# A change to a kernel

A Trainium2 kernel in raw Bass. Each change is traced through the code before it is run; then its result is given, and at the end why.

## The inputs

From the reference program:

~~~python
D_MODEL = 1024
BATCH = 1
SEQ = 1024
DEPTH = 1
D_MIX = D_MODEL
SSM_WIDTH = D_MIX // 2
SSM_GROUP = 16
SSM_GROUPS = SSM_WIDTH // SSM_GROUP
SSM_STATE = 64
MLA_HEADS = 4
QK_NOPE = 128
QK_ROPE = 64
QK_DIM = QK_NOPE + QK_ROPE
V_HEAD = 128
MLA_WIDTH = MLA_HEADS * V_HEAD
Q_LORA = 256
KV_LORA = 128
PLE_DIM = 256
ROPE_THETA = 10000.0
Q_BLOCK = 128
LN_EPS = 1e-5
RMS_EPS = 1e-6
DT_MIN = 1e-3
DT_MAX = 1e-1
MAX_POS_OFFSET = 4096
DEEPNORM_ALPHA = (2 * DEPTH) ** 0.25
DEEPNORM_BETA = (8 * DEPTH) ** -0.25
IN_SPLITS = (SSM_WIDTH, SSM_WIDTH, Q_LORA, KV_LORA, QK_ROPE, MLA_WIDTH)
D_IN = sum(IN_SPLITS)
IN_SPLIT_POINTS = tuple(int(v) for v in np.cumsum(IN_SPLITS)[:-1])
GRID_W = 64
HEAD_DIM = 64
N_HEADS_DIL = 8
N_HEADS_NA = 8
WIDTH_DIL = N_HEADS_DIL * HEAD_DIM
WIDTH_NA = N_HEADS_NA * HEAD_DIM
DIL_PATTERNS = ((128, 1), (512, 4), (2048, 16))
QUERY_BLOCK = 64
NA_ROWS_MAX = 8
NA_COLS = 16
T5_BUCKETS = 32
T5_MAX_DISTANCE = 1024
D_FF = 2816
CONV_WIDTH = 3
def setup_inputs(seed=0):
    out = dict(first_inputs(seed))
    for name, value in second_inputs(seed + 1).items():
        if name != "x":
            out[name + "_2"] = value
    return out
def setup_inputs(seed=0):
    import zlib
    import numpy as np
    out = dict(_drawn_inputs(seed))
    spreads = {}
    factors = {'a_re': 64.0,
     'a_im': 64.0,
     'log_dt': 64.0,
     'b_re': 64.0,
     'b_im': 64.0,
     'c_re': 64.0,
     'c_im': 64.0,
     'b_glu': 8.0,
     'q_norm_g': 8.0,
     'kv_norm_g': 8.0,
     'g_mix_2': 8.0,
     'g_ffn_2': 3.758,
     'conv_b_2': 8.0,
     'g_final_2': 2.704}
    for name, (base, spread) in spreads.items():
        noise = np.random.default_rng([zlib.crc32(name.encode()), seed]).standard_normal(out[name].shape)
        drawn = base * np.exp(spread * noise) if base else spread * noise
        out[name] = __import__('jax').numpy.asarray(drawn.astype(out[name].dtype))
    for name, factor in factors.items():
        out[name] = (out[name] * factor).astype(out[name].dtype)
    return out
~~~

## The kernel

This version passes the check below. Parts that the changes do not touch are left out, as marked.

~~~python
import math
from contextlib import ExitStack
import numpy as np
import concourse.bass as bass
from concourse import mybir
F32 = mybir.dt.float32
I32 = mybir.dt.int32
F32R = mybir.dt.float32r
ALU = mybir.AluOpType
ACT = mybir.ActivationFunctionType
P = 128
SEQ = 1024
# ... lines 13 to 15 left out
PAGE = 1024
# ... lines 17 to 21 left out
GROUPS, GC, STATE = 32, 16, 64
PAIRS = GROUPS // 2
STEP = P // GC
CHUNKS = SEQ // STEP
# ... lines 26 to 48 left out
def program(nc, t, out):
    with ExitStack() as ctx:
        sems = {}
        def S(name):
            name = ONE_COUNT.get(name, (name, 0))[0]
            if name not in sems:
                sems[name] = ctx.enter_context(nc.semaphore(name))
            return sems[name]
# ... lines 57 to 59 left out
        back = ctx.enter_context(nc.sbuf_tensor("back", [P, (PAGES - FRONT) * PAGE], F32))
        pages_at = nc.sbuf_base - PAGES * PAGE * 4
        def cols(a, b, parts=P):
            if b <= FRONT * PAGE:
                return front[0:parts, a:b]
            return back[0:parts, a - FRONT * PAGE:b - FRONT * PAGE]
        def rounded_pages(name, a, n):
            return [nc.alloc_sbuf_tensor_at(f"{name}_{k}", [P, PAGE], F32R, offset=pages_at + at * PAGE * 4)[:, :]
                    for k, at in enumerate(range(a, a + n) if isinstance(a, int) else a)]
        ps = ctx.enter_context(nc.psum_tensor("ps", [P, 8, BANK], F32))
        def sb(name, cols, dt=F32):
            return ctx.enter_context(nc.sbuf_tensor(f"sb_{name}", [P, cols], dt))
        def page(a, n=1, off=0):
            return cols(a * PAGE + off, (a + n) * PAGE + off)
# ... lines 74 to 78 left out
        ident = sb("ident", P)
# ... lines 80 to 85 left out
        small = sb("small", 24 * PAIRS)
        ptab = sb("ptab", 2 * PAIRS * 9)
        dsk = sb("dsk", GROUPS)
# ... lines 89 to 101 left out
        SS = page(12, 4).rearrange("p (i q n) -> p i q n", i=2, q=PAIRS)
        YF = pages(12, 4)
        GS = pages(16, 4)
        WB = page(20, 4).rearrange("p (i q n) -> p i q n", i=2, q=PAIRS)
# ... lines 106 to 109 left out
        UU = page(28, 4).rearrange("p (g n) -> p g n", g=GROUPS)
        TMPA = page(28, 2)
        TMPB = page(30, 2)
        PW = page(32, 4).rearrange("p (q i n) -> p q i n", q=PAIRS, i=2)
        TM = page(36, 4).rearrange("p (g n) -> p g n", g=GROUPS)
        GSB = TM[0:GC]
        CP = cols(40 * PAGE, 40 * PAGE + 2 * PAIRS * 144).rearrange("p (i q n) -> p i q n", i=2, q=PAIRS)
        _e0 = 40 * PAGE + 2 * PAIRS * 144
        EE = cols(_e0, _e0 + 2 * PAIRS * CHUNKS).rearrange("p (i q n) -> p i q n", i=2, q=PAIRS)
        _bc = 48 * PAGE + 512
        BC = cols(_bc, _bc + 4 * 256).rearrange("p (i q c) -> p i q c", i=4, q=PAIRS)
        KB = cols(_bc + 1024, _bc + 1024 + 512).rearrange("p (i q c) -> p i q c", i=2, q=PAIRS)
        QNH, QNL = rounded_pages("q_high", 28, 4), rounded_pages("q_low", 4, 4)
        KNH, KNL = rounded_pages("k_high", 36, 4), rounded_pages("k_low", 8, 4)
        QRS = rounded_pages("q_rot_parts", 32, 4)
        KRH, KRL = rounded_pages("k_rot_high", 44, 1)[0], rounded_pages("k_rot_low", 46, 1)[0]
# ... lines 126 to 132 left out
        def sm(x):
            return small[:, x * PAIRS:(x + 1) * PAIRS]
# ... lines 135 to 137 left out
        x_dram = nc.dram_tensor("ssm_in_by_feature", (512, SEQ), F32, kind="Internal").ap()
# ... lines 139 to 143 left out
        DV = cols(12 * PAGE, 12 * PAGE + 19 * BANK).rearrange("p (s d) -> p s d", s=19)
# ... lines 145 to 148 left out
        NSC = [cols(32 * PAGE + 768 * k, 32 * PAGE + 768 * (k + 1)) for k in range(2)]
        NP = [cols(32 * PAGE + 768 * k, 32 * PAGE + 768 * (k + 1)) for k in range(2, 5)]
        _pt = 36 * PAGE
        NPT = [[cols(_pt + 768 * k + 384 * i, _pt + 768 * k + 384 * (i + 1)) for i in range(2)] for k in range(2)]
        NB = cols(38 * PAGE, 41 * PAGE).rearrange("p (b i v r c) -> p b i v r c", b=2, i=2, v=2, r=16)
        COLM = cols(41 * PAGE, 41 * PAGE + 24)
        VTR = pages(16, 4)
        MRG, GT = pages(20, FT), pages(38, 2)
        U2_G, P1_G, U3_G, S2_G = (cols(40 * PAGE + BANK * k, 40 * PAGE + BANK * (k + 1)) for k in range(4))
# ... lines 158 to 160 left out
        U2_, P1_, U3_, S2_ = (cols(26 * PAGE + BANK * k, 26 * PAGE + BANK * (k + 1)) for k in range(4))
        TEMPS_4 = (page(38), page(39), page(16))
        TEMPS_5 = (page(39), page(40), page(41))
        HV, HV2, H4 = pages(24, FT), pages(20, FT), pages(16, 4)
        X3, X4 = pages(12, FT), pages(4, FT)
        H_ALL = [nc.alloc_sbuf_tensor_at(n, [P, FT * PAGE], F32R, offset=pages_at + a * PAGE * 4)[:, :]
                 .rearrange("p (k t) -> p k t", k=FT) for n, a in (("h_high", 4), ("h_low", 42))]
        HH, HL = ([x[:, k, :] for k in range(FT)] for x in H_ALL)
        WR = rounded_pages("w_parts", 34, 4)
        IN_ORDER = (0, 1, 2, 3, 4, 5, 6, 7, 12, 13, 14, 15, 10, 8, 9, 11)
# ... lines 171 to 179 stand in the diff
        WR_LAST = rounded_pages("w_parts_last", 42, 2)
        WR_1 = rounded_pages("w_parts_1", 36, 4)
        MH, ML = rounded_pages("mix_high", (15, 14, 48, 49, 42, 43, 44, 45), 8), \
            rounded_pages("mix_low", (16, 17, 18, 19, 24, 25, 26, 27), 8)
        UH, UL = rounded_pages("u_high", (12, 13, 41, 20, 21, 22, 23, 40), 8), \
            rounded_pages("u_low", (16, 17, 18, 19, 24, 25, 26, 27), 8)
        WR_PG = rounded_pages("w_parts_pg", (48, 49), 2)
        def w_parts_1(b):
# ... lines 188 to 194 left out
        GATE_FIRST = rounded_pages("gate_first", 20, 2)
        AR = rounded_pages("ffn_parts", (32, 33, 40, 41, 12, 13, 14, 15), 8)
        WR_UP = rounded_pages("up_parts", (16, 17, 34, 36, 35, 37), 6)
# ... lines 198 to 201 left out
        def half_of_page(a, i):
            return cols(a * PAGE + i * BANK, a * PAGE + (i + 1) * BANK)
# ... lines 204 to 210 left out
        WR_OUT = rounded_pages("out_parts", (34, 36, 35, 37, 32, 33), 6)
# ... lines 212 to 220 left out
        BH = rounded_pages("branch_high", (12, 13, 14, 15, 32, 33, 40, 41), 8)
        BL = rounded_pages("branch_low", (28, 29, 30, 31, 16, 17, 18, 19), 8)
        WR_GATES = rounded_pages("gate_parts", (34, 36, 35, 37, 32, 33), 6)
# ... lines 224 to 254 left out
        def attention_pe(pe, A, bufs, items, per_turn, turns, before):
            SBUF, PTB = bufs
            n, step, used = len(items), 0, 0
            for what in steps_of(items, per_turn, turns):
# ... lines 259 to 263 left out
                if isinstance(what, str):
                    x = int(what)
                    pe.wait_ge(S(f"{A}_out_read"), (x + 1) * per_turn)
                    for k in range(8):
                        mm = pe.transpose(pair[:, k * P:(k + 1) * P], turns[x][0][:, k, :], ident[:])
# ... lines 269 to 484 left out
        def dl_act(act):
            for u in range(DL_UNITS + DL_OUT):
# ... lines 487 to 501 left out
                if o >= 0 and o % 4 == 3:
                    hp, half = divmod(o // 4, 2)
# ... lines 504 to 589 left out
        def na_act(act):
            for u in range(NA_UNITS + OUT_LAG):
# ... lines 592 to 611 left out
                if o >= 0 and o % 4 == 3:
                    hp, half = divmod(o // 4, 2)
# ... lines 614 to 653 left out
        def spread_tiles(pe, x, bank=4):
# ... lines 655 to 776 left out
        def rstd_dve(dve, N, kts, src, centered, T, between=None):
# ... lines 778 to 814 left out
        def latent_spread_pe(pe, N):
# ... lines 816 to 818 left out
            else:
                pe.wait_ge(S("ssm_ps_read"), 24)
# ... lines 821 to 883 left out
            pe.wait_ge(S("pp_free"), 5)
            pp_half(pe, 13)
            pe.wait_ge(S("norm_std"), 1)
            pp_half(pe, 14)
            pe.wait_ge(S("pp_free"), 8)
            pp_half(pe, 15)
        def in_high(act, i):
# ... lines 891 to 902 stand in the diff
        def embed_act(act):
            def projected(s, n, done):
                m, nt = divmod(s, 2)
                act.wait_ge(S("pp_tile"), s + n)
                act.activation(PP_FIRST[m // 4][:, m % 4, nt * BANK:(nt + n) * BANK],
                               ps[:, PP_BANK[s]:PP_BANK[s] + n, :].rearrange("p a b -> p (a b)"),
                               ACT.Copy).then_inc(S("pp_free"), 1)
# ... lines 910 to 923 left out
            in_high(act, 0)
            projected(11, 1, 6)
            in_high(act, 1)
            late = {0: 12, 2: 13, 3: 14, 5: 15}
            for k in range(FT):
                act.wait_ge(S("norm_scaled"), k + 1)
                act.activation(XH[k], XN[:, k, :], ACT.Identity, bias=V("ln_emb_b", k)).then_inc(S("norm_ready"), 1)
# ... lines 931 to 956 left out
        TEMPS_2 = (cols(48 * PAGE + 512, 49 * PAGE + 512), page(32), page(32))
        LATENT_ROOT = {"kv_norm": cols(49 * PAGE + 512, 49 * PAGE + 768), "q_norm": cols(33 * PAGE, 33 * PAGE + 256)}
# ... lines 959 to 968 left out
        B_MERGE = B_QK2 + 16
# ... lines 970 to 978 left out
        FIRST, N_GATES = 2, 8
# ... lines 980 to 1062 left out
        def _(sp):
            def load(b, q, src, cols=PAGE):
                sp.dma_start(ring[:, b % RING, 0:cols], src).then_inc(S(f"w_landed{b % RING}"), 16)
# ... lines 1066 to 1096 left out
            def slot_free(b):
# ... lines 1098 to 1100 left out
                if KINDS[o - B_WOUT] == "summed":
                    X = UP if o >= B_UP else OUT if o >= B_WOUT2 else GATES
                    n, half = divmod(o - X.base, 2)
# ... lines 1104 to 1153 left out
            def gates_out(n):
                sp.wait_ge(S("block_act"), GATES.act["s", 2 * n + 1] if n < FIRST else GATES.act["v", n])
                for half in range(2):
                    sp.dma_start(gate_spill[2 * n + half], GT[:, half, :]).then_inc(S("gates_out"), 16)
# ... lines 1158 to 1209 left out
        def _(pool):
            def ada_sum(a):
# ... lines 1212 to 1215 left out
                pool.tensor_tensor(rows, rows, csilu[:].unsqueeze(2).to_broadcast((P, FT, P)), ALU.mult)\
# ... lines 1217 to 1222 left out
            def in_low(i):
                pool.wait_ge(S("win_high"), i + 1)
                pool.tensor_tensor(IN_LOW[i], ring[:, IN_BLOCK[i] % RING, :], IN_HIGH[i].bitcast(F32), ALU.subtract)\
                    .then_inc(S("win_split"), 1)
            for i in range(IN_FIRST):
                in_low(i)
            pool.wait_ge(S("act_step"), ACT_STEP["c_ready"])
            ada_sum(0)
# ... lines 1231 to 1238 stand in the diff
                in_low(i)
# ... lines 1240 to 1249 stand in the diff
                        pool.dma_start(TM[s * GC:(s + 1) * GC, :, s * GC:P], GSB[:, :, 0:P - s * GC])\
                            .then_inc(S("tm_landed"), 16)
            ada_sum(12)
            pool.wait_ge(S("dve_step"), DVE_STEP["states_ready"])
            pool.dma_start(page(47).bitcast(I32), t["pos"].partition_broadcast(P)).then_inc(S("pos_landed"), 16)
            ada_sum(13)
            ada_sum(14)
            ada_sum(15)
            pool.wait_ge(S("gate_out0"), 64)
            pool.wait_ge(S("gate_out1"), 64)
            pool.wait_ge(S("z_tile"), N_IN)
# ... lines 1261 to 1263 left out
            pool.wait_ge(S("dve_step"), DVE_STEP["cm_zero"])
            for half in range(2):
                pool.dma_start(page(46)[64 * half:64 * half + 64, :], KR[0:64, :]).then_inc(S("kr_landed"), 16)
                pool.dma_start(page(47)[64 * half:64 * half + 64, :], KR[64:128, :]).then_inc(S("kr_landed"), 16)
            pool.dma_start(CM[:, SEQ - P:SEQ], t["causal"]).then_inc(S("cm_landed"), 16)
            pool.wait_ge(S("ssm_ps_read"), 32)
            for s in range(STEP):
                pool.dma_start(y_dram.rearrange("(g c) t -> c g t", c=GC)[:, :, s * CHUNKS:(s + 1) * CHUNKS],
                               UU[s * GC:(s + 1) * GC, :, :]).then_inc(S("y_in_dram"), 16)
            pool.wait_ge(S("y_in_dram"), 16 * STEP)
# ... lines 1274 to 1277 left out
            for k in range(4):
                pool.tensor_tensor(MH[k], GS[:, k, :], zero[:, 0:1].to_broadcast((P, PAGE)), ALU.add)\
# ... lines 1280 to 1284 left out
            def split(b, i=0, per=0):
                n, more = nth(b), KINDS[b - B_WOUT:b - B_WOUT + per].count("split")
                pool.wait_ge(S(f"w_landed{b % RING}"), i * (16 * per // RING) + 16 * (b // RING + 1))
                if (n >= 2 or per) and b < B_DOWN:
                    if 0 <= b - B_MERGE - 2 * N_GATES < 2:
                        pool.wait_ge(S("tile_done"), GATES.all_done() - 4 + 2 * (b - B_MERGE - 2 * N_GATES))
                    elif B_UP <= b < B_UP + 2:
                        pool.wait_ge(S("tile_done"), OUT.all_done() - 1 + b - B_UP)
                    elif b == B_UP + 2:
                        pool.wait_ge(S("up_low_used"), 1)
                    elif b == B_UP + 3:
                        pass
                    elif not B_WPG + 6 <= b < B_V1:
                        pool.wait_ge(S("w_used"), i * more + (B_WOUT + whole(b) - (2 if b == B_WPG + 4 else 1)))
                elif B_DOWN <= b < B_DOWN + 2:
                    pool.wait_ge(S("tile_done"), UP.all_done() - 4 + 2 * (b - B_DOWN))
                elif b == B_DOWN + N_UP - 1:
                    pool.wait_ge(S("ffn_split"), N_UP + 8)
                elif b >= B_DOWN + 2:
# ... lines 1304 to 1307 left out
                elif B_UP <= b < B_UP + 4:
                    high, low = w_parts_up(b - B_UP)
                elif b < B_DOWN + N_UP - 1:
# ... lines 1311 to 1313 left out
                if not (B_WPG + 6 <= b < B_V1 or b == B_UP + 3):
                    pool.tensor_tensor(high, raw, zero[:, 0:1].to_broadcast((P, PAGE)), ALU.add)\
# ... lines 1316 to 1411 left out
        def _(act):
            act.dma_start(small[:, 0:3 * PAIRS], t["ssm"][:, 0:3 * PAIRS]).then_inc(S("vec_landed"), 16)
# ... lines 1414 to 1417 left out
            act.wait_ge(S("dve_step"), DVE_STEP["dt_are"])
            act.activation(sm(6), sm(4), ACT.Exp).then_inc(S("act_step"), 1)
            act.wait_ge(S("dve_step"), DVE_STEP["theta_reduced"])
# ... lines 1421 to 1424 left out
            act.dma_start(ident[:], t["ident"]).then_inc(S("consts_landed"), 16)
            act.dma_start(BC, t["ssm"][:, 3 * PAIRS:].rearrange("p (i q c) -> p i q c", i=4, q=PAIRS))\
                .then_inc(S("consts_landed"), 16)
            act.dma_start(dsk[0:GC, :], t["dsk"]).then_inc(S("consts_landed"), 16)
            act.dma_start(rope_c[:], t["rope_c"]).then_inc(S("consts_landed"), 16)
            embed_act(act)
            in_high(act, 2)
            in_high(act, 3)
            def z(tile, dst, func):
                act.wait_ge(S("z_tile"), tile + 1)
                src = two(2 * (tile % (4 if tile < IN_FIRST else 2)))
                if tile < 4:
                    dst = dst.rearrange("p (s n) -> p n s", s=STEP)
                    src = src.rearrange("p (n s) -> p n s", s=STEP)
# ... lines 1439 to 1443 left out
            def gate(tile):
                n = tile - 4
                at = page((12 if n < 4 else 20) + n % 2)
                if n >= 2:
                    act.wait_ge(S(f"gate_out{n % 2}"), 16 * (n // 2))
                z(tile, at, ACT.Silu)
                act.wait_ge(S("z_free"), tile + 1)
                act.dma_start(silu_dram[n], at).then_inc(S(f"gate_out{n % 2}"), 16)
            z(0, XS[:, 0, :], ACT.Copy)
            in_high(act, 4)
            z(1, XS[:, 1, :], ACT.Copy)
            in_high(act, 5)
            z(2, XS[:, 2, :], ACT.Copy)
            z(3, XS[:, 3, :], ACT.Copy)
            act.wait_ge(S("z_free"), 4)
            act.dma_start(x_dram.rearrange("(k p) t -> p k t", p=P), XS).then_inc(S("x_in_dram"), 16)
            in_high(act, 6)
# ... lines 1461 to 1490 stand in the diff
            gate(11)
            in_high(act, 14)
            act.wait_ge(S("gate_out0"), 16 * 4)
            act.wait_ge(S("gate_out1"), 16 * 4)
            z(12, CKV, ACT.Copy)
            act.wait_ge(S("dve_step"), DVE_STEP["g_skip"])
            act.wait_ge(S("z_free"), 13)
            latent_square_act(act, 0)
            in_high(act, 15)
# ... lines 1500 to 1503 left out
            act.wait_ge(S("dve_step"), DVE_STEP["states_ready"])
# ... lines 1505 to 1509 left out
            for x in range(24, 32):
                r, odd = (x - 24) // 2, x % 2
                act.wait_ge(S("ssm_ps"), x + 1)
                act.activation(UU[:, 8 * r + odd:8 * r + 8:2, :],
                               ps[:, STATE_BANK[(x - 24) % 4], :].rearrange("p (g n) -> p g n", g=4), ACT.Copy)\
                    .then_inc(S("ssm_ps_read"), 1)
                if x == 27:
                    act.wait_ge(S("dve_step"), DVE_STEP["angle_reduced"])
# ... lines 1518 to 1528 left out
            act.wait_ge(S("y_in_dram"), 16 * STEP)
# ... lines 1530 to 1560 left out
            for m in range(8):
                act.wait_ge(*T("pg_tile", m + 1))
                act.activation(X2[:, m, :], two(2 * (m % 2)), ACT.Sigmoid).then_inc(S("pg_free"), 1)
                for h in {0: (3,), 1: (4,), 3: (5,), 4: (6,), 5: (7,)}.get(m, ()):
# ... lines 1565 to 1772 left out
            def centre(n, half, src):
                if n > 0:
                    act.wait_ge(S("ffn_ready"), n)
                act.activation(UPB[:, half, :], src, ACT.Identity, scale=one(conv, n + (2 + half) * N_UP),
                               bias=one(conv, n + (6 + half) * N_UP)).then_inc(S("block_act"), 1)
# ... lines 1778 to 1792 left out
            for half in range(2):
                act.wait_ge(S("tile_done"), UP_TILE + half + 1)
# ... lines 1795 to 1867 left out
        def _(dve):
# ... lines 1869 to 1873 left out
            def tt(o, a, b, op):
                link(dve.tensor_tensor(o, a, b, op))
# ... lines 1876 to 1901 left out
            dve.sem_inc(S("ones_set"), 1)
            dve.wait_ge(S("vec_landed"), 32)
            dve.wait_ge(S("act_step"), ACT_STEP["dt_ready"])
            dve.tensor_tensor(sm(4), sm(3), sm(0), ALU.mult).then_inc(S("dve_step"), 1)
            tt(sm(5), sm(3), sm(1), ALU.mult)
            reduce_angle(sm(5), sm(9))
            dve.sem_inc(S("dve_step"), 1)
# ... lines 1909 to 1913 left out
            PT = ptab[:].rearrange("p (i q j) -> p i q j", i=2, q=PAIRS)
# ... lines 1915 to 1932 left out
            def smalls(a, n):
                return cols(28 * PAGE + a * 512, 28 * PAGE + a * 512 + PAIRS * n)\
                    .rearrange("p (q n) -> p q n", q=PAIRS)
            for m in (1, 2, 4):
                last = slice(m, m + 1)
                cmul(pre[:, :, m + 1:2 * m + 1], pim[:, :, m + 1:2 * m + 1],
                     pre[:, :, 1:m + 1], pim[:, :, 1:m + 1],
                     pre[:, :, last].to_broadcast((P, PAIRS, m)), pim[:, :, last].to_broadcast((P, PAIRS, m)),
                     smalls(0, m))
            kre, kim = (sm(x).unsqueeze(2).to_broadcast((P, PAIRS, 8)) for x in (11, 12))
# ... lines 1943 to 1946 left out
            for k in range(FT):
                dve.wait_ge(S("norm_ready"), tiles_to("ln_emb", k + 1))
                dve.scalar_tensor_tensor(XL[k], XN[:, k, :], V("ln_emb_b", k), XH[k].bitcast(F32), ALU.add, ALU.subtract)\
                    .then_inc(S("x_low"), 1)
            dve.wait_ge(S("consts_landed"), 64)
            def steps_by_channels(x, n):
                return x.unsqueeze(3).to_broadcast((P, PAIRS, n, GC))
            def channels_by_steps(x, n):
                return x.unsqueeze(2).to_broadcast((P, PAIRS, n, GC))
            def by_step(x, n):
                return x.rearrange("p q (s c) -> p q s c", c=GC)
            W0, W1 = by_step(WB[:, 0], 8), by_step(WB[:, 1], 8)
            ta = page(32, 2).rearrange("p (q s c) -> p q s c", q=PAIRS, c=GC)
            tb = page(34, 2).rearrange("p (q s c) -> p q s c", q=PAIRS, c=GC)
# ... lines 1961 to 1969 left out
            dve.sem_inc(S("dve_step"), 1)
            kre, kim = (sm(x).unsqueeze(2).to_broadcast((P, PAIRS, GC)) for x in (11, 12))
# ... lines 1972 to 1975 left out
            tc = cols(28 * PAGE, 28 * PAGE + PAIRS * 144).rearrange("p (q s c) -> p q s c", q=PAIRS, c=GC)
# ... lines 1977 to 1984 left out
            dve.sem_inc(S("dve_step"), 1)
# ... lines 1986 to 1991 left out
            while m < CHUNKS:
                n = min(PAIRS, BANK // m)
                for q in range(0, PAIRS, n):
                    qs = slice(q, q + n)
                    cmul(EE[:, 0, qs, m:2 * m], EE[:, 1, qs, m:2 * m], EE[:, 0, qs, 0:m], EE[:, 1, qs, 0:m],
                         sm(8)[:, qs].unsqueeze(2).to_broadcast((P, n, m)), sm(7)[:, qs].unsqueeze(2).to_broadcast((P, n, m)),
                         cols(_bc, _bc + n * m).rearrange("p (q n) -> p q n", q=n))
# ... lines 1999 to 2017 stand in the diff
                tt(T2, s1, e1, ALU.mult)
                tt(s0, s0, e0, ALU.mult)
                tt(s0, s0, T2, ALU.add)
                tt(T2, s1, e0, ALU.mult)
                tt(T2, T2, T1, ALU.subtract)
                for q in range(PAIRS // 2):
                    at = half * PAIRS // 2 + q
                    decay = sm(6)[:, at:at + 1].to_broadcast((P, CHUNKS))
                    dve.tensor_tensor_scan(T1[:, q, :], decay, s0[:, q, :], 0.0, ALU.mult, ALU.add)\
                        .then_inc(S("scanned"), 1)
                    dve.tensor_tensor_scan(s1[:, q, :], decay, T2[:, q, :], 0.0, ALU.mult, ALU.add)\
                        .then_inc(S("scanned"), 1)
                dve.wait_ge(S("scanned"), PAIRS * (half + 1))
                tt(T2[:, :, n1], T1[:, :, n1], e0[:, :, n1], ALU.mult)
                tt(T1[:, :, n1], T1[:, :, n1], e1[:, :, n1], ALU.mult)
                tt(s0[:, :, 1:], s1[:, :, n1], e1[:, :, n1], ALU.mult)
                tt(s0[:, :, 1:], T2[:, :, n1], s0[:, :, 1:], ALU.subtract)
                tt(T2[:, :, n1], s1[:, :, n1], e0[:, :, n1], ALU.mult)
                tt(s1[:, :, 1:], T2[:, :, n1], T1[:, :, n1], ALU.add)
            link(dve.memset(S0[:, :, 0:1], 0.0))
            link(dve.memset(S1[:, :, 0:1], 0.0))
            dve.sem_inc(S("dve_step"), 1)
# ... lines 2040 to 2044 left out
            dve.wait_ge(S("consts_landed"), 64)
            link(dve.tensor_scalar(COS, COS, rope_c[:, 0:1], None, ALU.mult))
            reduce_angle(COS, SIN)
            dve.sem_inc(S("dve_step"), 1)
# ... lines 2049 to 2055 left out
            dve.sem_inc(S("dve_step"), 1)
            dve.wait_ge(S("z_tile"), 16)
# ... lines 2058 to 2061 left out
            dve.wait_ge(S("ssm_ps"), 32)
# ... lines 2063 to 2070 left out
            for m in range(2):
# ... lines 2072 to 2074 left out
                dve.sem_inc(S("qr_free"), 1)
# ... lines 2076 to 2080 left out
            dve.sem_inc(S("dve_step"), 1)
# ... lines 2082 to 2084 left out
            def gated_state(m):
                link(dve.tensor_tensor(GS[:, m, :].rearrange("p (n s) -> p s n", s=STEP),
                                       GS[:, m, :].rearrange("p (n s) -> p s n", s=STEP),
                                       page(20 + m % 2).rearrange("p (s n) -> p s n", s=STEP), ALU.mult))
                dve.sem_inc(S("glu_used"), 1)
# ... lines 2090 to 2093 left out
            def last_gated(i):
                if i == 1:
                    gated(3)
                elif i == 2:
# ... lines 2098 to 2131 left out
            def modulation_1():
# ... lines 2133 to 2135 left out
                dve.sem_inc(S("gains_made"), 1)
# ... lines 2137 to 2149 left out
            def mean_square():
# ... lines 2151 to 2154 left out
                dve.sem_inc(S("mean_square"), 1)
# ... lines 2156 to 2205 left out
            dve.sem_inc(S("gains_made"), 1)
# ... lines 2207 to 2272 left out
            def out_sum(n, p, what, tile, t):
# ... lines 2274 to 2277 left out
                m, bank = 2 * n + tile, up_bank(n) + {1: 0, 6: 0, 7: 0, 4: 0, 2: 1, 5: 2, 3: 2}[p]
# ... lines 2279 to 2281 left out
                if what in ("c21", "c12"):
                    dve.wait_ge(S("block_dve"), OUT.dve[what, n])
                    dve.sem_inc(S("x3_ready"), 1)
            def merged(m):
                a, b, bank = MRG[:, m, :], GT[:, m % 2, :], 4 * (m % 2)
# ... lines 2287 to 2289 left out
                dve.tensor_tensor(a, a, two(bank), ALU.mult).then_inc(S("branch_read"), 1)
                dve.tensor_tensor(b, b, two(bank + 2), ALU.mult).then_inc(S("branch_read"), 1)
# ... lines 2292 to 2364 left out
            def taps(n, half, src):
                y = UPB[:, half, :]
                dve.wait_ge(S("block_act"), centred_up(n, half))
                dve.scalar_tensor_tensor(y[:, 1:], src[:, :SEQ - 1], one(conv, n + (half * N_UP)), y[:, 1:],
                                         ALU.mult, ALU.add).then_inc(S("block_dve"), 1)
                dve.wait_ge(S("block_dve"), UP.dve["left_" + "vg"[half], n])
# ... lines 2371 to 2449 left out
        def _(pe):
            def block_landed(b, q=None):
                pe.wait_ge(S(f"w_landed{b % RING}"), 16 * (b // RING + 1) if q is None else q * 16 + 16)
            def tile(bank, slot, rhs, kts=FT, at=0, start=True, stop=True, k0=0, step=P, give_back=False, ready=None,
                     between=None):
                for k in range(kts):
                    if ready:
                        ready(k)
                    if between and k == kts // 2:
                        between()
                    for nt in range(2):
                        mm = pe.matmul(ps[:, bank + nt, :], ring[:, slot, at + k * step:at + k * step + P],
# ... lines 2462 to 2479 left out
            def products(bank, w_high, w_low, high, low, give_back=None, ready=None, between=None, step=None, columns={}):
                for k in range(FT):
# ... lines 2482 to 2485 left out
                    if between and k == FT // 2:
                        between()
                    for n, (w_, x_) in enumerate(((w_high, high), (w_high, low), (w_low, high))):
                        for nt in range(2):
                            mm = pe.matmul(ps[:, bank + nt, :], w_[:, k * P:(k + 1) * P],
# ... lines 2491 to 2497 left out
            def tile3(bank, slot, give_back=None, waits=None, between=None, step=None):
                ready = None if waits is None else lambda k: pe.wait_ge(S("h_split"), waits + k + 1)
                return products(bank, WR[slot], WR[2 + slot], HH, HL, give_back, ready, between, step)
            def in_products(bank, parts, x_, start=False, stop=False, ready=None, between=None):
                for k in range(FT):
                    if ready:
                        ready(k)
                    if between and k in between:
                        ada_column(between[k], "ada_used")
                    for n, w_ in enumerate(parts):
                        for nt in range(2):
                            mm = pe.matmul(ps[:, bank + nt, :], w_[:, k * P:(k + 1) * P],
                                           x_[k][:, nt * BANK:(nt + 1) * BANK], start=start and k == 0 and n == 0,
                                           stop=stop and k == FT - 1 and n == len(parts) - 1)
                return mm
            def in_first():
                for i in range(IN_FIRST):
                    pe.wait_ge(S("win_split"), i + 1)
                    if i == 0:
                        in_products(0, (IN_HIGH[0], IN_LOW[0]), XH, start=True, ready=lambda k:
                                    pe.wait_ge(S("norm_ready"), tiles_to("ln_emb", k + 1))).then_inc(S("win_low_used"), 1)
                    else:
                        in_products(2 * i, (IN_LOW[i],), XH, start=True).then_inc(S("win_low_used"), 1)
                        in_products(2 * i, (IN_HIGH[i],), XH)
                for i in range(IN_FIRST):
                    in_products(2 * i, (IN_HIGH[i],), XL, stop=True,
                                ready=None if i else lambda k: pe.wait_ge(S("x_low"), k + 1)).then_inc(S("z_tile"), 1)
            def in_tile(i):
                bank = 2 * (i % 2)
                pe.wait_ge(S("win_split"), i + 1)
                pe.wait_ge(S("z_free"), i - 3 if i < IN_FIRST + 2 else i - 1)
# ... lines 2529 to 2535 stand in the diff
            pe.wait_ge(S("act_step"), ACT_STEP["c_ready"])
            pe.wait_ge(S("pp_free"), 7)
            in_first()
            for i in range(IN_FIRST, 8):
                in_tile(i)
            pe.wait_ge(S("dve_step"), DVE_STEP["w_table"])
            pe.wait_ge(S("consts_landed"), 64)
            for x in range(8):
                if x >= 2:
                    pe.wait_ge(S("ssm_ps_read"), x - 1)
                for j in range(4):
                    mm = pe.transpose(ps[:, 5 + x % 2, j * P:(j + 1) * P], WB[:, j % 2, 2 * x + j // 2, :],
# ... lines 2548 to 2556 stand in the diff
                    q = 4 * r + j
# ... lines 2558 to 2575 stand in the diff
            latent_sums_pe(pe, 0)
            in_tile(14)
            in_tile(15)
            pe.sem_inc(S("w_used"), B_UKV)
            latent_sums_pe(pe, 1)
            pe.wait_ge(S("dve_step"), DVE_STEP["states_ready"])
            pe.wait_ge(S("tm_landed"), 16 * (STEP - 1))
            latent_spread_pe(pe, "kv_norm")
            for r in range(4):
                if r < 2:
                    pe.wait_ge(S("z_free"), 15 + r)
                else:
                    pe.wait_ge(S("ssm_ps_read"), 22 + 2 * r)
                def state(j, odd):
                    return ps[:, STATE_BANK[2 * (r % 2) + odd], j * P:(j + 1) * P]
                for j in range(4):
                    for odd in range(2):
                        g = 8 * r + 2 * j + odd
                        mm = pe.matmul(state(j, odd), TM[:, g, :], UU[:, g, :], start=j == 0, stop=False,
                                       skip_group_check=True)
                for j in range(4):
                    for i in range(2):
                        for odd in range(2):
                            h, q = slice(64 * odd, 64 * odd + 64), 4 * r + j
                            mm = pe.matmul(state(j, odd), CP[h, i, q, GC:GC + P], SS[h, i, q, :], start=False,
                                           stop=j == 3 and i == 1, skip_group_check=True)
                            if j == 3 and i == 1:
                                mm.then_inc(S("ssm_ps"), 1)
# ... lines 2604 to 2610 stand in the diff
            block_landed(B_UKV)
            for m in range(4):
                if m < 2:
                    pe.wait_ge(S("ssm_ps_read"), 30 + 2 * m)
                if m >= 2:
                    pe.wait_ge(*T("kv_free", m - 1))
                    pe.wait_ge(*T("k_low", m - 1))
                tile(2 * (m % 2), b % RING, lambda k: CKV, kts=1, at=m * P).then_inc(S("kv_tile"), 1)
# ... lines 2619 to 2629 left out
            pe.sem_inc(S("w_used"), 1)
# ... lines 2631 to 2640 left out
            pe.sem_inc(S("w_used"), 1)
# ... lines 2642 to 2644 left out
            for m in range(2):
                if m == 1:
                    pe.wait_ge(S("ada_read"), 1)
                    pe.wait_ge(S("ssm_ps_read"), 32)
# ... lines 2649 to 2652 left out
            pe.sem_inc(S("w_used"), 1)
            pe.wait_ge(*T("yg_ready", 4))
            pe.wait_ge(S("qr_free"), 1)
            for m in range(4):
# ... lines 2657 to 2662 left out
                if m % 2:
                    pe.wait_ge(*T("glu_tile", m + 1))
                    pe.sem_inc(S("w_used"), 1)
            pe.wait_ge(S("dve_step"), DVE_STEP["rotary_ready"])
# ... lines 2667 to 2669 left out
            def split_with_ada(base, a0, done, free, before, high, low, first, ready, columns):
                for m in range(first, 8):
# ... lines 2672 to 2675 left out
                    elif before:
# ... lines 2677 to 2737 left out
            def values_turned(A, s):
                if A == "na":
                    src, bank = lambda j: VTR[:, j, s * P:(s + 1) * P], 5 + s % 2
                else:
                    bank = 5 + s % 3
# ... lines 2743 to 2750 left out
            def qk_tiles(A, base, a0):
                sets, banks = (8, 2) if A == "na" else (19, 3)
                for m in range(8):
# ... lines 2754 to 2759 left out
                    tile3(2 * (m % 2), n % 2, "w_used" if m else None,
                          between=(lambda: ada_column(a0 + m - 1, "raw_used")) if m else None)\
# ... lines 2762 to 2770 left out
            def values(A, base):
# ... lines 2772 to 2802 left out
                pe.sem_inc(S("w_used"), 1)
# ... lines 2804 to 2859 left out
            pe.sem_inc(S("w_used"), 1)
            block_products(GATES, {7: FT + 1, 6: FT + 2, 5: FT + 3, 4: FT + 4},
                           ("block_act", (GATES.act["s", 1], GATES.act["s", 3])))
            for m in range(8):
                n, bank = nth(B_MERGE + 2 * N_GATES + m), 4 * (m % 2)
# ... lines 2865 to 2882 left out
            pe.sem_inc(S("w_used"), 1)
# ... lines 2884 to 2938 left out
            for half in range(2):
                n = nth(B_UP + 2 + half)
                pe.wait_ge(S("w_split"), n + 1)
                products(4 + 2 * half, *w_parts_up(2 + half), HH, HL, "w_used").then_inc(S("tile_done"), 1)
# ... lines 2943 to 2983 left out
def kernel(**inputs):
# ... lines 2985 to 2993 left out
    def cols(v):
        return v.reshape(-1, P).T
# ... lines 2996 to 3073 left out
~~~

## The check

Each version is built for the chip and then run in the instruction-level simulator with its race detector on. The run must end, and the outputs must be finite and agree with the reference within bounds. A version can fail by a data race, a semaphore race, a deadlock, NaN or inf, wrong values, a read of memory that it has not written, or a refusal by the build. The simulator fills memory that was never written with NaN and refuses most reads of bytes that still belong to an earlier tile.

## Change 1, to the kernel above

~~~diff
--- before.py
+++ after.py
@@ -171,9 +171,9 @@
         N_IN, IN_FIRST = len(IN_ORDER), 4
         IN_BLOCK = [i if i < IN_FIRST else 5 + 2 * (i - IN_FIRST) for i in range(N_IN)]
         XH, XL = rounded_pages("x_high", (16, 17, 18, 19, 24, 25, 26, 27), FT), HH
-        IN_PAGES = (36, 37, 38, 39, 36, 37, 38, 39, 14, 15, 22, 23, 34, 35, 34, 35)
-        _in_high = dict(zip((36, 37, 38, 39, 14, 15, 22, 23, 34, 35),
-                            rounded_pages("w_in_high", (36, 37, 38, 39, 14, 15, 22, 23, 34, 35), 10)))
+        IN_PAGES = (36, 37, 38, 39, 36, 37, 38, 39, 14, 22, 23, 22, 34, 35, 34, 35)
+        _in_high = dict(zip((36, 37, 38, 39, 14, 22, 23, 34, 35),
+                            rounded_pages("w_in_high", (36, 37, 38, 39, 14, 22, 23, 34, 35), 9)))
         IN_HIGH = [_in_high[a] for a in IN_PAGES]
         RING_LOW = rounded_pages("w_in_low", 0, RING)
         IN_LOW = [RING_LOW[b % RING] for b in IN_BLOCK]
@@ -891,12 +891,14 @@
             act.wait_ge(S(f"w_landed{IN_BLOCK[i] % RING}"), 16 * (IN_BLOCK[i] // RING + 1))
             if 4 <= i < 8:
                 act.wait_ge(S("z_tile"), i - 3)
-            elif i in (8, 9):
+            elif i == 8:
                 act.wait_ge(S("x_in_dram"), 16)
-            elif i in (10, 11):
+            elif i in (9, 10):
                 act.wait_ge(S("ssm_ps"), 8)
+            elif i == 11:
+                act.wait_ge(S("z_tile"), 10)
             elif i in (12, 13):
-                act.wait_ge(S("ssm_ps"), 24)
+                act.wait_ge(S("ssm_ps"), 16)
             elif i >= 14:
                 act.wait_ge(S("z_tile"), i - 1)
             act.activation(IN_HIGH[i], ring[:, IN_BLOCK[i] % RING, :], ACT.Copy).then_inc(S("win_high"), 1)
@@ -1231,8 +1233,15 @@
             ada_sum(1)
             in_low(4)
             in_low(5)
+            def gather(s):
+                pool.dma_start(UU[s * GC:(s + 1) * GC, :, :],
+                               x_dram.rearrange("(g c) t -> c g t", c=GC)[:, :, s * CHUNKS:(s + 1) * CHUNKS])\
+                    .then_inc(S("u_landed"), 16)
             for i in range(6, N_IN):
                 ada_sum(i - 4)
+                if i in (8, 9):
+                    gather(4 * i - 30)
+                    gather(4 * i - 29)
                 if i == 9:
                     pool.wait_ge(S("z_tile"), 8)
                     pool.memset(TM, 0.0).then_inc(S("pool_step"), 1)
@@ -1240,10 +1249,9 @@
                 if i == 7:
                     pool.wait_ge(S("x_in_dram"), 16)
                     pool.wait_ge(S("dve_step"), DVE_STEP["cp_table"])
-                    for s in range(STEP):
-                        pool.dma_start(UU[s * GC:(s + 1) * GC, :, :],
-                                       x_dram.rearrange("(g c) t -> c g t", c=GC)[:, :, s * CHUNKS:(s + 1) * CHUNKS])\
-                            .then_inc(S("u_landed"), 16)
+                if i in (7, 8):
+                    gather(4 * i - 28)
+                    gather(4 * i - 27)
                 if i == 14:
                     pool.wait_ge(S("dve_step"), DVE_STEP["g_skip"])
                     for s in range(1, STEP):
@@ -1461,30 +1469,30 @@
             act.wait_ge(S("x_in_dram"), 16)
             for tile in range(4, 8):
                 gate(tile)
-                if tile < 7:
+                if tile < 6:
                     in_high(act, tile + 3)
             for x in range(8):
                 act.wait_ge(S("ssm_ps"), x + 1)
                 act.activation(PW[:, 2 * x:2 * x + 2, :, :].rearrange("p q i n -> p (q i n)"),
                                ps[:, 5 + x % 2, :], ACT.Copy).then_inc(S("ssm_ps_read"), 1)
+            in_high(act, 9)
             in_high(act, 10)
             gate(8)
+            act.wait_ge(S("gate_out1"), 32)
+            for x in range(16, 24):
+                q4, i = (x - 16) // 2, x % 2
+                act.wait_ge(S("ssm_ps"), x - 7)
+                act.activation(SS[:, i, 4 * q4:4 * q4 + 4, :].rearrange("p q n -> p (q n)"),
+                               ps[:, 5 + x % 2, :], ACT.Copy).then_inc(S("ssm_ps_read"), 1)
+            gate(9)
+            in_high(act, 11)
             act.wait_ge(S("pool_step"), POOL_STEP["tm_zero"])
             for x in range(8, 16):
                 r, odd = (x - 8) // 2, x % 2
-                act.wait_ge(S("ssm_ps"), x + 1)
+                act.wait_ge(S("ssm_ps"), x + 9)
                 act.activation(GSB[:, 8 * r + odd:8 * r + 8:2, :],
                                ps[0:GC, 5 + x % 2, :].rearrange("p (g n) -> p g n", g=4), ACT.Copy)\
                     .then_inc(S("ssm_ps_read"), 1)
-            in_high(act, 11)
-            gate(9)
-            act.wait_ge(S("gate_out0"), 16 * 3)
-            act.wait_ge(S("gate_out1"), 16 * 3)
-            for x in range(16, 24):
-                q4, i = (x - 16) // 2, x % 2
-                act.wait_ge(S("ssm_ps"), x + 1)
-                act.activation(SS[:, i, 4 * q4:4 * q4 + 4, :].rearrange("p q n -> p (q n)"),
-                               ps[:, 5 + x % 2, :], ACT.Copy).then_inc(S("ssm_ps_read"), 1)
             in_high(act, 12)
             gate(10)
             in_high(act, 13)
@@ -1999,19 +2007,21 @@
                 csquare(sm(8), sm(7), sm(9), sm(10))
                 m *= 2
             dve.sem_inc(S("dve_step"), 1)
+            def skip():
+                dve.wait_ge(S("ssm_ps_read"), 24)
+                dve.wait_ge(S("consts_landed"), 64)
+                dg = cols(_bc, _bc + GROUPS * GC, GC).rearrange("p (g c) -> p g c", g=GROUPS)
+                tt(dg, ident[0:GC, 0:GC].unsqueeze(1).to_broadcast((GC, GROUPS, GC)),
+                   dsk[0:GC, :].unsqueeze(2).to_broadcast((GC, GROUPS, GC)), ALU.mult)
+                tt(GSB[:, :, 0:GC], GSB[:, :, 0:GC], dg, ALU.add)
+                dve.sem_inc(S("dve_step"), 1)
+            T1, T2 = (page(a).rearrange("p (q n) -> p q n", q=PAIRS // 2) for a in (32, 33))
             dve.wait_ge(S("ssm_ps_read"), 16)
-            dve.wait_ge(S("consts_landed"), 64)
-            dve.wait_ge(S("consts_landed"), 64)
-            dg = cols(_bc, _bc + GROUPS * GC, GC).rearrange("p (g c) -> p g c", g=GROUPS)
-            tt(dg, ident[0:GC, 0:GC].unsqueeze(1).to_broadcast((GC, GROUPS, GC)),
-               dsk[0:GC, :].unsqueeze(2).to_broadcast((GC, GROUPS, GC)), ALU.mult)
-            tt(GSB[:, :, 0:GC], GSB[:, :, 0:GC], dg, ALU.add)
-            dve.sem_inc(S("dve_step"), 1)
-            T1, T2 = (page(a).rearrange("p (q n) -> p q n", q=PAIRS // 2) for a in (32, 33))
-            dve.wait_ge(S("ssm_ps_read"), 24)
             S0, S1 = SS[:, 0], SS[:, 1]
             n1 = slice(0, CHUNKS - 1)
             for half in range(2):
+                if half:
+                    skip()
                 qs = slice(half * PAIRS // 2, (half + 1) * PAIRS // 2)
                 e0, e1, s0, s1 = EE[:, 0, qs], EE[:, 1, qs], SS[:, 0, qs], SS[:, 1, qs]
                 tt(T1, s0, e1, ALU.mult)
@@ -2529,7 +2539,7 @@
                 in_products(bank, (IN_LOW[i],), XH, start=True).then_inc(S("win_low_used"), 1)
                 if i == IN_FIRST:
                     pe.wait_ge(S("z_free"), 3)
-                in_products(bank, (IN_HIGH[i],), XH, between={0: 0, 4: 1} if i == IN_FIRST else {0: i - 3})
+                in_products(bank, (IN_HIGH[i],), XH, between={4: {0: 0, 4: 1}, 5: {}, 15: {0: 11, 7: 12}}.get(i, {0: i - 4}))
                 in_products(bank, (IN_HIGH[i],), XL, stop=True).then_inc(S("z_tile"), 1)
             pe.wait_ge(S("ones_set"), 1)
             embed_pe(pe)
@@ -2548,9 +2558,21 @@
                                       ident[:])
                 mm.then_inc(S("ssm_ps"), 1)
             in_tile(8)
+            pe.wait_ge(S("u_landed"), 16 * STEP)
+            for x in range(16, 24):
+                pe.wait_ge(S("ssm_ps_read"), x - 9)
+                q4, i = (x - 16) // 2, x % 2
+                for j in range(4):
+                    q = 4 * q4 + j
+                    for g2 in range(2):
+                        mm = pe.matmul(ps[64 * g2:64 * g2 + 64, 5 + x % 2, j * P:(j + 1) * P],
+                                       PW[:, q, i, 64 * g2:64 * g2 + 64], UU[:, 2 * q + g2, :],
+                                       start=True, stop=True)
+                mm.then_inc(S("ssm_ps"), 1)
+            in_tile(9)
             pe.wait_ge(S("dve_step"), DVE_STEP["cp_table"])
             for x in range(8, 16):
-                pe.wait_ge(S("ssm_ps_read"), x - 1)
+                pe.wait_ge(S("ssm_ps_read"), x + 7)
                 r, odd = (x - 8) // 2, x % 2
                 h = slice(64 * odd, 64 * odd + 64)
                 for j in range(4):
@@ -2558,18 +2580,6 @@
                     for i in range(2):
                         mm = pe.matmul(ps[0:GC, 5 + x % 2, j * P:(j + 1) * P], KB[h, i, q, :],
                                        CP[h, i, q, 0:P], start=i == 0, stop=i == 1)
-                mm.then_inc(S("ssm_ps"), 1)
-            in_tile(9)
-            pe.wait_ge(S("u_landed"), 16 * STEP)
-            for x in range(16, 24):
-                pe.wait_ge(S("ssm_ps_read"), x - 1)
-                q4, i = (x - 16) // 2, x % 2
-                for j in range(4):
-                    q = 4 * q4 + j
-                    for g2 in range(2):
-                        mm = pe.matmul(ps[64 * g2:64 * g2 + 64, 5 + x % 2, j * P:(j + 1) * P],
-                                       PW[:, q, i, 64 * g2:64 * g2 + 64], UU[:, 2 * q + g2, :],
-                                       start=True, stop=True)
                 mm.then_inc(S("ssm_ps"), 1)
             for i in range(10, 14):
                 in_tile(i)
@@ -2604,7 +2614,7 @@
                 if r == 0:
                     latent_sums_pe(pe, 2)
                     ada_column(13, "ada_used")
-                elif r == 2:
+                elif r == 3:
                     latent_spread_pe(pe, "q_norm")
             pe.wait_ge(S("norm_ready"), tiles_to("kv_norm", 1))
             b = B_UKV
~~~

### Trace

**Step 1. The hunks.**
- `IN_PAGES`: tile 9 moves from page 15 to 22, tile 10 from 22 to 23, tile 11 from 23 to 22; page 15 leaves `_in_high`.
- `in_high`: new guards for tiles 9 and 11 to 13 (`ssm_ps`, `z_tile`).
- Pool: the eight `UU` gathers are spread over trips 7, 8 and 9.
- ACT: `in_high(9)` comes later; the `SS` evacuation (x=16..23) precedes the `GSB` one (x=8..15); gate waits change.
- DVE: the skip addition moves between the scan halves; the wait before the first half is now 16.
- PE `in_tile`: `ada_column` indices shift.
- PE: state matmuls move before `in_tile(9)`, KB·CP after it; wait numbers change.
- PE: the `q_norm` spread moves from r=2 to r=3.

**Step 2. Do the recycled pages have live readers?**
Tile 8 uses page 14, inside `SS` (12 to 15). `SS[:, 1]` is written at x=17 after `wait_ge(S("ssm_ps"), x - 7)` = 10. PE issues those matmuls after `in_tile(8)`, and matmuls complete in program order, so page 14 has been read. Pool's read of it in `in_low(8)` precedes `win_split` 9, which `in_tile(8)` awaited.
Pages 22 and 23 belong to `WB`. Tiles 9 and 10 wait for `ssm_ps` 8, the end of the eight transposes.
Tile 11 reuses page 22 after `z_tile` 10, which is `in_tile(9)`'s last product; Pool's read of it precedes `win_split` 10.
Tiles 12 and 13 write pages 34 and 35 of `PW`. Its readers, the state matmuls, now hold `ssm_ps` counts 9 to 16, so 16 covers them all.

**Step 3. Can the gate spills still be reading pages 12 and 13 when SS is written?**
Gates 4 to 7 are n=0..3, on pages 12, 13, 12, 13. `gate(8)`, n=4, waits `gate_out0` at 32, so n=0 and 2 have landed. The added `wait_ge(S("gate_out1"), 32)` covers n=1 and 3. No further `gate_out1` increment has been issued, since `gate(9)` comes later on ACT, so 32 has one meaning. The dropped 48s covered pages 20 and 21, which `SS` does not touch.

**Step 4. Counts and banks.**
x=16 uses bank 5 and waits `ssm_ps_read` 7, the read of x=6 in bank 5. x=17 waits 8. x=18 waits 9, the read of x=16. x=23 waits 14, the read of x=21.
Then x=8 waits 15, the read of x=22 in bank 5; x=9 waits 16; x=10 waits 17, the read of x=8; x=15 waits 22, the read of x=13.
On ACT, x=16 waits `ssm_ps` 9 and x=23 waits 16; x=8 waits 17 and x=15 waits 24. Each number names its own producer.

**Step 5. Are the gathers complete and ordered?**
Trip 7 issues 4·7−28=0 and 1, after `x_in_dram` and `cp_table`. Trip 8 issues 4·8−30=2 and 3 first, then 4 and 5. Trip 9 issues 6 and 7 before its memset. That is all of 0..7 once, and `16 * STEP` = 128 asks for the full total. The later ones inherit the trip-7 waits by Pool order.
Could PE, holding at `u_landed` after `in_tile(8)`, starve Pool? Gathers 6 and 7 need `in_low(8)`, already required by `in_tile(8)`, and `ada_sum(5)`. Whatever frees that block is column 3, in `in_tile(7)`. No cycle.

**Step 6. The ada columns.**
Tile 4 does 0 and 1, tile 5 none, tile 6 does 2, tile 14 does 10, tile 15 does 11 and 12. Every column 0..12 appears once and in order.
`IN_BLOCK[i]` is 2i−3 for i≥4, so the even blocks between are taken as the ada blocks, block 2i−4 holding column i−4. `RING` and the lines that release these blocks' slots are left out; four slots fits the printed page numbers. Then, from i=8 on, block 2i−4 reuses column i−6's slot, freed in `in_tile(i-2)`, later than before. Does `in_high(i)` on ACT then block what `in_tile(i-2)` needs? That tile needs `z_free` i−3, hence gates through i−4.
For i=8, ACT has done `gate(4)` and `gate(5)`. For i=10, `in_tile(8)` needs gates through 6 and the transposes evacuated; both precede `in_high(9)`. For i=11, `gate(9)` has run. For i=12, `in_tile(10)` needs `gate(8)` and the evacuations x=8..13, all earlier. For i=13, `in_tile(11)` needs `gate(9)`. For i=14 and 15, gates 10 and 11 come first.
Column 12 in `in_tile(15)` needs Pool's `ada_sum(12)`, behind `in_low(15)`, which that tile has already awaited, and a slot freed by column 10 in `in_tile(14)`. It moves.

**Step 7. The DVE move.**
`T1` and `T2` are pages 32 and 33 of `PW`. The wait at 16 means every `SS` evacuation is done, and so every state matmul. `SS` is complete for half 0.
`skip()` waits 24, the last `GSB` evacuation, before it changes `GSB`. Its scratch `dg` at `_bc` spans 512 columns; `EE` ends at 40·1024+4608+4096=49664, exactly `_bc`, and `KB` starts 1024 later. So half 1's operands are untouched.
`g_skip` still increments before `states_ready`, with no other `dve_step` between, so the named counts keep their order. The removed duplicate `consts_landed` wait leaves one.

Does the later `g_skip` deadlock? Pool waits for it in trip 14 after `in_low(14)`, and ACT before `in_high(15)`. DVE needs only the 24 evacuations, which ACT made before `in_high(12)`. It closes.

`GSB` is written by ACT after `tm_zero`, and that wait still stands before x=8. The memset itself waits `z_tile` 8, so pages 36 to 39 are free.

**Step 8. The q_norm spread after r=3.**
r=3 waits `ssm_ps_read` 28. ACT increments to 28 at x=27 before it waits `angle_reduced`, so a DVE held for this spread cannot keep r=3 from running, even if its unseen lines before `angle_reduced` consume the spread. r=3 increments `ssm_ps` to 32 before the spread, so ACT's later evacuations do not need it. The spread's full body is left out; r=3 already followed it in the old order without sharing its bank usefully.

**Step 9. UU rewritten early?**
ACT writes `UU` groups 8r.. only after `ssm_ps` 25 and up. The moved state matmuls and the same r's TM matmuls are earlier on PE, and other r's read other groups. Nothing is overwritten early.

**Step 10. Weighing.**
No fault was found in the printed lines. The riskiest new access is the early `SS` write over pages 12 to 14, closed by `act.wait_ge(S("gate_out1"), 32)`, by `gate(8)`'s wait on `gate_out0`, and by the `ssm_ps` waits behind `in_tile(8)`. What remains is the unseen ring release and the spread's body. The forecast is a pass.

Verdict before the run: it passes the check (chance of passing: 87 in 100).

### Result

The version passed the check. It also gave the right result on a Trainium2 chip.

## Why change 1 passed

A near version failed with a data race:

~~~text
RaceCondition: Single-core race (core 0)
WRITE(back) without proper synchronization with prior op READ(back) that updates gate_out1 to 32, but this WRITE only waited on gate_out1 >= 16. The prior op is SDMA packets on HWDGE queue of Activation (qActDynamicHW) engines 0,1,2,3,4,5,6,7,8,9,10,11,12,13,14,15 (#12 on engine 0).
Prior Instruction I-2748 : ACT DMACopy wait:S[z_free]>=8 out=[dt.float32@first_gates_set+393216:[[1024, 128], [1, 1024]]] in=[dt.float32@back_set+1024:[[38912, 128], [1, 1024]]] queue=qActDynamicHW mode=Copy oob_is_err=True cce_op=AluOpType.bypass single_packet=False ant_dge_precooked=True  update:S[gate_out1]+=16
[cut]
~~~

From that version to this one:

~~~diff
--- before.py
+++ after.py
@@ -1479,4 +1479,5 @@
             in_high(act, 10)
             gate(8)
+            act.wait_ge(S("gate_out1"), 32)
             for x in range(16, 24):
                 q4, i = (x - 16) // 2, x % 2
~~~

The easiest place to break was the early evacuation into `SS`, whose first half lies on pages 12 and 13. `gate` also spills from those pages: tiles 4 to 7 are n = 0 to 3, on pages 12, 13, 12, 13. The parent wrote `SS` only after `gate(9)` and waits of `16 * 3` on both gate semaphores. The change writes it before `gate(9)`, so fresh cover is needed.

Page 12 is covered by `gate(8)` itself: n = 4 waits `gate_out0` at 32. For page 13, the last wait before the loop would be the one for tile 7, at 16, which covers only tile 5's spill. `act.wait_ge(S("gate_out1"), 32)` adds tile 7's.

The near version lacks exactly that line. Its message names the `DMACopy` I-2748, which waits `z_free` 8 (tile 7), writes spill slot 3 and brings `gate_out1` to 32, against a write of `back` that had waited only for 16. The writing instruction's id is cut; it is likely the activation for x = 20, the first to reach page 13 through `SS[:, 0, 8:12, :]`.

The rule comes from the DMA skill page and the message: only the full completion count shows that a DMA has finished, so wait for that count before an engine overwrites a page it reads.

The trace in hindsight. The forecast was right. Step 3 decided it: it named pages 12 and 13, the counts of 32 on both semaphores and the added line; the near run reported the page 13 and `gate_out1` part of that. Recounted: the `ssm_ps_read` waits run 7 to 14 and then 15 to 22, the gathers cover 0 to 7 once, and `EE` ends at 49664, which is `_bc`. Step 6 rested on the unprinted `RING` and ring release, and step 8 partly on the unprinted body of `latent_spread_pe` and a loose remark about its bank. The pass settles both doubts for the simulator, and the right result from the chip run agrees.

To carry over. When a write is moved ahead of an instruction whose semaphore wait also protected its buffer, list each DMA still reading those pages and check that a remaining wait reaches that DMA's full count, on each semaphore separately.
